# A change to a kernel

A Trainium2 kernel in raw Bass. Each change is traced through the code before it is run; then its result is given, and at the end why.

## The inputs

From the reference program:

~~~python
D_MODEL = 1024
BATCH = 1
SEQ = 512
DEPTH = 1
PLE_DIM = 256
HEAD_DIM = 64
MOBA_HEADS = 8
MOBA_BLOCK = 256
MOBA_TOPK = 3
MOBA_Q_CHUNK = 32
NSA_HEADS = 8
NSA_KV_GROUPS = 2
NSA_HPG = NSA_HEADS // NSA_KV_GROUPS
NSA_CMP_LEN = 32
NSA_CMP_STRIDE = 16
NSA_CMP_HIDDEN = 2 * HEAD_DIM
NSA_SEL_BLOCK = 64
NSA_SEL_TOPN = 16
NSA_WINDOW = 512
NSA_Q_CHUNK = 64
WIN_Q_BLOCK = 128
REL_BUCKETS = 32
REL_MAX_DIST = 128
N_ATTN_HEADS = MOBA_HEADS + NSA_HEADS
MOBA_WIDTH = MOBA_HEADS * HEAD_DIM
NSA_WIDTH = NSA_HEADS * HEAD_DIM
NSA_KV_WIDTH = NSA_KV_GROUPS * HEAD_DIM
NSA_GATE_COLS = 3 * NSA_HEADS
MERGE_COLS = 2 * D_MODEL
IN_SIZES = (MOBA_WIDTH, MOBA_WIDTH, MOBA_WIDTH, NSA_WIDTH) + (NSA_KV_WIDTH,) * 6 + (NSA_GATE_COLS, MERGE_COLS)
IN_COLS = 3 * MOBA_WIDTH + NSA_WIDTH + 6 * NSA_KV_WIDTH + NSA_GATE_COLS + MERGE_COLS
D_FF = 128 * (-(-8 * D_MODEL // (3 * 128)))
CONV_W = 3
RMS_EPS = 1e-6
SCALE = HEAD_DIM ** -0.5
kernel_name = 'hybrid_moba_nsa_convffn_ple'
~~~

The reference program's inputs, by name, type and shape:

~~~text
x: float32 [1, 512, 1024]
p: float32 [1, 1, 512, 256]
rel_bias: float32 [16, 32]
attn_norm: float32 [1, 1024]
w_in: float32 [1, 1024, 4888]
moba_q_gain: float32 [1, 64]
moba_k_gain: float32 [1, 64]
nsa_q_gain: float32 [1, 64]
nsa_k_gain: float32 [1, 3, 64]
cmp_pos_k: float32 [1, 32, 64]
cmp_w1_k: float32 [1, 2048, 128]
cmp_w2_k: float32 [1, 128, 64]
cmp_pos_v: float32 [1, 32, 64]
cmp_w1_v: float32 [1, 2048, 128]
cmp_w2_v: float32 [1, 128, 64]
w_br_moba: float32 [1, 512, 1024]
w_br_nsa: float32 [1, 512, 1024]
w_o: float32 [1, 1024, 1024]
ffn_norm: float32 [1, 1024]
w_up: float32 [1, 1024, 5632]
conv_w: float32 [1, 3, 5632]
conv_b: float32 [1, 5632]
w_down: float32 [1, 2816, 1024]
w_ple_gate: float32 [1, 1024, 1024]
w_ple: float32 [1, 256, 1024]
~~~

## The kernel

This version passes the check below. Parts that the changes do not touch are left out, as marked.

~~~python
from contextlib import ExitStack
import numpy as np
import concourse.bass as bass
from concourse import mybir
ALU = mybir.AluOpType
ACT = mybir.ActivationFunctionType
F32 = mybir.dt.float32
F32R = mybir.dt.float32r
I32 = mybir.dt.int32
AX = mybir.AxisListType.X
P = 128
S, D, DH = 512, 1024, 64
NT, KT = S // P, D // P
DFF, PLE = 2816, 256
NF = DFF // P
HM = HN = 8
GR = 2
CMP_LEN, CMP_STRIDE = 32, 16
NCMP = (S - CMP_LEN) // CMP_STRIDE + 1
CW = 384
C_MQ, C_MK, C_NQ, C_KC, C_KS, C_NG, C_MG = 0, 512, 1536, 2048, 2304, 2816, 2840
NPAIR = 8
# ... lines 23 to 32 left out
def attention_steps():
    steps, u = [], 0
    for n in range(NPAIR):
        for e in range(2):
            for br in (["own"] if n < 4 else ["slc", "win", "cmp"]):
                tiles = range(1) if br == "cmp" else range(NT)
                for i in tiles:
                    steps.append(dict(n=n, e=e, br=br, i=i, u=u, last=(i == tiles[-1]), first=False, k=0))
# ... lines 41 to 43 left out
    for t, s in enumerate(steps):
# ... lines 45 to 48 left out
def layer(nc, A, out):
    STEPS = attention_steps()
    T = len(STEPS)
# ... lines 52 to 58 stand in the diff
        return {0: 0, 5: 3, 7: 3}.get(w, 1)
    def nvec(w):
        return 2 if w in (6, 8) else 4
    W_UNITS = 9
    GATE, j = {}, 2
    for n in range(NPAIR):
        if n in (1, 3):
            for k in range(KT):
                if k:
                    GATE[first_t[n] + k - 1] = (j, range(k, k + 1) if k > 1 else range(0, 2))
# ... lines 69 to 97 left out
    LAG = 3
    VLAG = LAG + 2
# ... lines 100 to 105 left out
    for mg in range(2):
        CHUNKS += [("bra", mg, kt) for kt in range(4)] + [("brb", mg, kt) for kt in range(4)]
    for mg in range(2):
# ... lines 109 to 113 left out
    for mg in range(2):
# ... lines 115 to 119 left out
    RING = 8
# ... lines 121 to 123 left out
    win = A["w_in"].rearrange("l (k p) n -> (l k) p n", p=P)
# ... lines 125 to 136 left out
    with ExitStack() as ctx:
        def sem(n):
            return ctx.enter_context(nc.semaphore(n))
        R = ctx.enter_context(nc.sbuf_tensor("split_arena", [P, 38912], F32R))
        F = ctx.enter_context(nc.sbuf_tensor("plain_arena", [P, 14280], F32))
        PS = ctx.enter_context(nc.psum_tensor("banks", [P, 8, 512], F32))
        def r3(o, a, b):
            return R[:, o:o + a * b].rearrange("p (a b) -> p a b", a=a)
        def f3(o, a, b):
            return F[:, o:o + a * b].rearrange("p (a b) -> p a b", a=a)
        hTh, hTl = r3(0, KT, S), r3(4096, KT, S)
        Wh, Wl = r3(8192, KT, CW), r3(8192 + KT * CW, KT, CW)
        Gh, Gl = r3(14336, KT, P), r3(15360, KT, P)
        PTh = R[:, 16384:20480].rearrange("p (u j q) -> p u j q", u=2, j=NT)
        PTl = R[:, 20480:24576].rearrange("p (u j q) -> p u j q", u=2, j=NT)
# ... lines 152 to 160 stand in the diff
        W2h, W2l = r3(8192, RING, 512), r3(12288, RING, 512)
        mTh, mTl = r3(16384, KT, S), r3(20480, KT, S)
        pTh, pTl = r3(36864, 2, S), r3(37888, 2, S)
        gTh, gTl = r3(16384, NF, S), r3(16384 + NF * S, NF, S)
# ... lines 165 to 170 left out
        qkv = f3(8192, NT, CW)
# ... lines 172 to 174 left out
        ystage = F[:, 11776:12288]
# ... lines 176 to 223 left out
        skew_out = sem("skew_out")
        w1k_in = sem("w1k_in")
        y_out, g_out = sem("y_out"), sem("g_out")
        y_in = sem("y_in")
        pool_const = sem("pool_const")
# ... lines 229 to 233 left out
        cmp_hidden, cmp_out, cmp_turned = sem("cmp_hidden"), sem("cmp_out"), sem("cmp_turned")
# ... lines 235 to 245 left out
        v_hi, v_lo = sem("v_hi"), sem("v_lo")
# ... lines 247 to 252 left out
        kcn_done = sem("kcn_done")
        vc_hi, vc_lo = sem("vc_hi"), sem("vc_lo")
        kc_hi, kc_lo = sem("kc_hi"), sem("kc_lo")
# ... lines 256 to 262 stand in the diff
        w2_hi, w2_lo, chunk_done = sem("w2_hi"), sem("w2_lo"), sem("chunk_done")
        xg_in = sem("xg_in")
        sq_summed = sem("sq_summed")
# ... lines 266 to 305 left out
        def vslot(n, br):
            if n < 4:
                return n % 3
            return ((3, 1), (0, 2))[(n - 4) // 2][0 if br == "slc" else 1]
# ... lines 310 to 321 left out
        def _(sp):
            for tt in range(NT):
                sp.dma_start(xnat[:, tt, :], x_d[tt]).then_inc(x_in[tt], 16)
            def load_unit(w, kts):
                for kt in kts:
# ... lines 327 to 332 left out
                    else:
                        n = w - 5
                        sp.dma_start(raw[:, kt, 0:P], win[kt][:, C_NQ + n * P:C_NQ + (n + 1) * P]).then_inc(raw_in[kt], 16)
                        if n % 2 == 0:
# ... lines 337 to 339 left out
                            for v in range(2):
                                sp.dma_start(dst[:, v], src[:, v, :, g * DH:(g + 1) * DH]).then_inc(raw_in[kt], 16)
            def load_strips(n):
                if n >= 2:
                    sp.wait_ge(biased, last_t[n - 2] + 1)
# ... lines 345 to 352 left out
                sp.dma_start(graw[:, :, :], A["w_in"].rearrange("l (k p) n -> p (l k) n", p=P)[
                    :, :, C_MG + j * P:C_MG + (j + 1) * P]).then_inc(graw_in, 16)
            def spill_gate(j):
# ... lines 356 to 362 stand in the diff
                      (rows[8:16, 0, :], A["ffn_norm"].rearrange("l (r c) -> (l r) c", c=P)),
                      (rows[CONVB:CONVB + 44, 0, :], A["conv_b"].rearrange("l (r c) -> (l r) c", c=P)),
# ... lines 365 to 369 left out
            def load_chunk(c):
                kind, a, kt = CHUNKS[c]
                if c >= RING:
                    sp.wait_ge(w2_lo, c - RING + 1)
# ... lines 374 to 380 left out
                sp.dma_start(dst, src).then_inc(raw2_in[c % RING], 16)
# ... lines 382 to 393 left out
            for c0, part in ((0, rtab), (S, masked)):
                width = part.shape[1]
                dst = bass.AP(tensor=skew_d.tensor, offset=c0, ap=[[P * PITCH, 16], [PITCH, P], [1, width]])
                sp.dma_start(dst, part.unsqueeze(1).broadcast_to([16, P, width])).then_inc(skew_out, 16)
# ... lines 398 to 400 left out
            sp.wait_ge(cmp_hidden, 1)
            sp.dma_start(w1k, w1_d[1]).then_inc(w1k_in, 16)
            load_gate_weights(2)
            sp.wait_ge(cmp_hidden, 2)
            sp.wait_ge(skew_out, 32)
# ... lines 406 to 409 left out
            for t in range(T):
# ... lines 411 to 420 left out
                if n == NPAIR - 1 and k == 5:
                    sp.wait_ge(y_out, 16 * 7)
# ... lines 423 to 426 left out
                for j, end in gate_end.items():
                    if t == end + 1:
# ... lines 429 to 438 stand in the diff
                    sp.wait_ge(br_sum, k - 1)
                sp.dma_start(gb[:, k % 2, :], gate_d[8 + k]).then_inc(gb_in[k % 2], 16)
# ... lines 441 to 450 left out
            for c in range(6, RING):
                load_chunk(c)
            sp.wait_ge(g_out, 16 * NGATE)
            sp.wait_ge(yt_lo[0], 4)
            sp.wait_ge(yt_lo[1], 3)
# ... lines 456 to 464 stand in the diff
                if c == 18:
                    load_gates_a(1)
# ... lines 467 to 498 left out
        def _(pool):
            pool.memset(ident, 0.0).then_inc(pool_const, 1)
            pool.memset(ones, 1.0).then_inc(pool_const, 1)
            pool.memset(neg8[:, 0:1], -(DH ** -0.5)).then_inc(pool_const, 1)
# ... lines 503 to 516 stand in the diff
            def split_unit(w, kts):
                c = ucols(w)
                for kt in kts:
                    if kt % 2:
                        pool.wait_ge(w_hi, KT * w + kt + 1)
                        pool.tensor_tensor(Wl[:, kt, 0:c], raw[:, kt, 0:c], Wh[:, kt, 0:c].bitcast(F32), ALU.subtract).then_inc(w_lo[1], 1)
            def split_gate(j):
                pool.wait_ge(g_hi, j + 1)
                pool.tensor_tensor(Gl[:, 4:8, :], graw[:, 4:8, :], Gh[:, 4:8, :].bitcast(F32), ALU.subtract).then_inc(g_lo[1], 1)
            def v_low(w):
# ... lines 527 to 542 stand in the diff
                pool.wait_ge(rstd_done, w)
                if w > 1:
                    pool.wait_ge(vec_filled, vec_number(w - 1, nvec(w - 1) - 1))
                for tt in range(2):
                    i = qkv[:, tt, 0:k * DH].rearrange("p (v c) -> p v c", v=k)
                    for a in range(2):
                        ins = pool.tensor_tensor(qn[:, tt, 0:k, a * DH:(a + 1) * DH], i,
                                                 rq[:, 4 * tt:4 * tt + k].unsqueeze(2).broadcast_to([P, k, DH]), ALU.mult)
                ins.then_inc(norm_done, 1)
            def split_chunk(c):
                pool.wait_ge(w2_hi, c + 1)
                pool.tensor_tensor(W2l[:, c % RING, :], raw2[:, c % RING, :], W2h[:, c % RING, :].bitcast(F32),
                                   ALU.subtract).then_inc(w2_lo, 1)
# ... lines 556 to 595 left out
            for c in range(NC):
                if c >= 4:
                    if c == 4:
                        pool.wait_ge(gate_filled, NGATE)
                    if c < RING:
                        pool.wait_ge(yt_hi, 2 * (c - 4) + 1)
                        pool.tensor_tensor(yTl[:, 2 * (c - 4), :], ytmp[:, 2 * (c - 4), :], yTh[:, 2 * (c - 4), :].bitcast(F32),
                                           ALU.subtract).then_inc(yt_lo[0], 1)
                    split_chunk(c)
                for mg in range(1):
                    for m in range(4):
                        if mg == 0 and c == cidx[("wo", mg, KT - 1)] + 7:
# ... lines 608 to 611 left out
                            else:
                                pool.wait_ge(ssq_done, kt)
                                pool.tensor_tensor(sumsq, sumsq, sqt[:, kt % 2, :], ALU.add).then_inc(ssq_done, 1)
                if c == cidx[("ple", 1, 0)] + 7:
                    for kt in range(KT):
                        pool.wait_ge(h2_hi, kt + 1)
                        pool.tensor_tensor(h2l[:, kt, :], hst[:, kt % 2, :], h2h[:, kt, :].bitcast(F32), ALU.subtract).then_inc(h2_lo, 1)
                for mg in range(2):
                    if c == cidx[("dn", mg, NF - 1)] + 7:
                        for m in range(4):
                            kt = 4 * mg + m
                            pool.wait_ge(x2_hi, kt + 1)
                            pool.tensor_tensor(h2l[:, kt, :], x1T[:, kt, :], h2h[:, kt, :].bitcast(F32), ALU.subtract).then_inc(x2_lo, 1)
        @block.scalar
        def _(act):
            for r0, n, src in ((GQ, 1, A["moba_q_gain"]), (GQ + 1, 1, A["moba_k_gain"]), (GQ + 2, 1, A["nsa_q_gain"]),
                               (GQ + 3, 3, A["nsa_k_gain"].rearrange("l b c -> (l b) c"))):
                act.dma_start(rows[r0:r0 + n, 0, :].rearrange("r (a c) -> r a c", a=2),
                              src.unsqueeze(1).broadcast_to([n, 2, DH])).then_inc(const_in, 16)
            act.dma_start(rbt, A["rel_bias"]).then_inc(rbt_in, 16)
            for tt in (0, 1, 3):
                act.wait_ge(x_in[tt], 16)
                nc.scalar.activation(R[:, 8192 + tt * D:8192 + (tt + 1) * D], xnat[:, tt, :], ACT.Square, accum_out=ssx[:, tt:tt + 1]).then_inc(x_sq, 1)
            def take_proj(w, tt):
# ... lines 636 to 640 left out
                if w > 1 and tt == 0:
                    act.wait_ge(norm_dve, w)
                    act.wait_ge(norm_done, w)
                    if w - 1 not in (6, 8):
                        act.wait_ge(v_lo, min(w - 1, 5) if w - 1 < 7 else 6)
                nc.scalar.activation(qkv[:, tt, 0:ucols(w)], PS[:, proj_bank(w, tt), 0:ucols(w)], ACT.Copy).then_inc(qkv_done, 1)
            def w_high(w, kts):
                for kt in kts:
                    wait_unit(act, w, kt)
                    nc.scalar.activation(Wh[:, kt, 0:ucols(w)], raw[:, kt, 0:ucols(w)], ACT.Copy).then_inc(w_hi, 1)
            def squares_tile(w, tt):
# ... lines 652 to 657 left out
                nc.scalar.activation(sqt2[:, q % 2, 0:nvec(w) * DH], qkv[:, tt, 0:nvec(w) * DH], ACT.Square).then_inc(sq_done, 1)
            def squares(w):
                k = nvec(w)
                act.wait_ge(qkv_done, 4 * w + 4)
                act.wait_ge(cmp_hidden, 1)
                nc.scalar.activation(sq[:, :, 0:k * DH], qkv[:, :, 0:k * DH], ACT.Square).then_inc(sq_done, 1)
            def v_high(w):
                n = w - 1
                act.wait_ge(qkv_done, 4 * w + 4)
# ... lines 667 to 680 stand in the diff
                act.wait_ge(vec_filled, vec_number(w, x))
                kind, s, e = vec_dst(w, x)
                if kind == "q":
                    if n >= 2:
                        act.wait_ge(score, last_t[n - 2] + 1)
                    g = cst[:, GQ + (0 if n < 4 else 2):GQ + (0 if n < 4 else 2) + 1]
                    dst = QQ[:, s, e, :]
                else:
                    if n >= 2:
                        act.wait_ge(score, last_t[min(n - 2, 3)] + 1)
                    g = cst[:, GQ + 1:GQ + 2] if n < 4 else cst[:, GQ + 4 + e:GQ + 5 + e]
                    dst = Kh[:, s, e, :]
                nc.scalar.activation(dst, PS[:, vec_bank(w, x), :], ACT.Copy, scale=g).then_inc(vec_hi, 1)
# ... lines 694 to 702 left out
            def pt_high(t):
                s = STEPS[t]
                act.wait_ge(turned, t + 1)
                if s["u"] >= 2:
                    act.wait_ge(pv_done, s["u"] - 1)
                if s["br"] == "cmp":
                    nc.scalar.activation(PTh[0:32, s["u"] % 2, 0, :], PS[0:32, 4 + t % 2, :], ACT.Copy).then_inc(pt_hi, 1)
                else:
# ... lines 711 to 716 stand in the diff
                    act.wait_ge(g_out, 16 * j)
                nc.scalar.activation(gstage, PS[:, 7, :], ACT.Tanh, scale=0.5).then_inc(gate_tanh, 1)
            def split_chunk(c):
                act.wait_ge(raw2_in[c % RING], 16 * (c // RING + 1))
                if c >= RING:
                    act.wait_ge(chunk_done, c - RING + 1)
# ... lines 723 to 725 left out
                nc.scalar.activation(W2h[:, c % RING, :], raw2[:, c % RING, :], ACT.Copy).then_inc(w2_hi, 1)
            act.wait_ge(cst_turned, 3)
            nc.scalar.activation(cst[:, 0:CONVW + P + 4], PS[:, 0, 0:CONVW + P + 4], ACT.Copy).then_inc(cst_done, 1)
            act.wait_ge(cst_done, 1)
            for kt in range(KT):
                act.wait_ge(x_turned, kt + 1)
                nc.scalar.activation(hTh[:, kt, :], PS[:, turn_bank(kt), :], ACT.Copy, scale=cst[:, kt:kt + 1]).then_inc(hT_hi, 1)
# ... lines 733 to 735 left out
            nc.scalar.activation(gsig, qkv[:, :, 256:280], ACT.Tanh, scale=0.5).then_inc(gsig_tanh, 1)
            for x in range(4):
                act.wait_ge(vec_filled, x + 1)
                nc.scalar.activation(tcmp[0:DH, x, :], PS[0:DH, vec_bank(0, x), :], ACT.Copy).then_inc(tcmp_a, 1)
# ... lines 740 to 742 left out
            for kv in range(2):
                act.wait_ge(cmp_hidden, kv + 1)
# ... lines 745 to 749 left out
                    take_gate(1)
            for x in range(4):
                vec_high(1, x)
# ... lines 753 to 764 stand in the diff
                ins = nc.scalar.activation(KCh[:, g, 0:NCMP], PS[:, cmp_bank["turned"], 32 * g:32 * g + NCMP], ACT.Copy, scale=cst[:, GQ + 3:GQ + 4])
            ins.then_inc(kc_hi, 1)
            take_proj(2, 2)
            for tt in range(3):
                squares_tile(2, tt)
            for t in range(T + LAG):
                n, k, w = (STEPS[t]["n"], STEPS[t]["k"], STEPS[t]["n"] + 2) if t < T else (NPAIR, 0, 0)
# ... lines 772 to 774 left out
                for j, end in gate_end.items():
                    if t == end + 1:
                        take_gate(j)
                        if j + 1 < NGATE:
                            act.wait_ge(graw_in, 16 * (j + 2))
                            nc.scalar.activation(Gh, graw, ACT.Copy).then_inc(g_hi, 1)
# ... lines 781 to 784 left out
                if t in VEC:
                    vec_high(*VEC[t])
                if t in SPLIT:
# ... lines 788 to 793 stand in the diff
                    act.wait_ge(gate_filled, NGATE)
                    act.wait_ge(y_in, 16 * 7)
                if T - 2 <= t < T + 2:
# ... lines 797 to 804 stand in the diff
                    act.wait_ge(xs_tr, tt + 1)
                    nc.scalar.activation(x1T[:, 4 * half:4 * half + 4, P * tt:P * (tt + 1)],
                                         PS[:, b, :].rearrange("p (k q) -> p k q", k=4), ACT.Copy).then_inc(xT_done, 1)
            def conv_bias(f):
                u, q = f // 2, f % 2
                act.wait_ge(chunk_done, cidx[("up", u, KT - 1)] + 1)
                for half, (dst, sm) in enumerate(((ya, ya_bias), (yl, yl_bias))):
# ... lines 812 to 825 left out
            def g_high(f):
# ... lines 827 to 829 left out
                nc.scalar.activation(gTh[:, f, :], ya[:, f % 2, :], ACT.Copy).then_inc(gT_hi, 1)
            def take_pp(k):
# ... lines 832 to 836 left out
                nc.scalar.activation(ppst[k % 4], PS[:, k % 4, :], ACT.Copy, scale=0.5).then_inc(pp_ev, 1)
            for c in range(RING, NC + 10):
# ... lines 839 to 842 left out
                if kind == "brb" and kt == 3:
                    for m in range(4):
                        i = 4 * a + m
                        act.wait_ge(br_sum, i + 1)
                        nc.scalar.activation(mTh[:, i, :], ga[:, m, :], ACT.Copy, scale=0.5).then_inc(mT_hi, 1)
                if kind == "wo" and a == 0 and kt in (2, 4, 5):
                    take_x({2: 1, 4: 2, 5: 3}[kt])
                if kind == "wo" and a == 0 and kt == 7:
                    for k in range(2):
                        act.wait_ge(p_tr, k + 1)
                        nc.scalar.activation(pTh[:, k, :], PS[:, 4 + k, :], ACT.Copy).then_inc(pT_hi, 1)
# ... lines 854 to 863 left out
                if kind == "ple" and (a, kt) == (1, 0):
                    act.wait_ge(bc_mm, 1)
                    nc.scalar.activation(rbc, PS[:, 4, :], ACT.Copy).then_inc(bc_done, 1)
                    for i in range(KT):
                        act.wait_ge(h2_f, i + 1)
                        nc.scalar.activation(h2h[:, i, :], hst[:, i % 2, :], ACT.Copy).then_inc(h2_hi, 1)
# ... lines 870 to 904 left out
        def _(dve):
# ... lines 906 to 1011 left out
            def vec_low(w, x):
# ... lines 1013 to 1015 left out
                if kind == "q":
                    c = GQ + (0 if n < 4 else 2)
                    nc.vector.scalar_tensor_tensor(out=QQ[DH:P, s, e, :], in0=PS[DH:P, vec_bank(w, x), :], scalar=cst[DH:P, c:c + 1],
                                                   in1=QQ[DH:P, s, e, :].bitcast(F32), op0=ALU.mult, op1=ALU.subtract).then_inc(vec_lo, 1)
                else:
                    c = GQ + 1 if n < 4 else GQ + 4 + e
                    nc.vector.scalar_tensor_tensor(out=Kl[:, s, e, :], in0=PS[:, vec_bank(w, x), :], scalar=cst[:, c:c + 1],
                                                   in1=Kh[:, s, e, :].bitcast(F32), op0=ALU.mult, op1=ALU.subtract).then_inc(vec_lo, 1)
            def bias(t):
# ... lines 1025 to 1036 left out
                else:
                    link(nc.vector.memset(sc_c, BIG))
                    for q in range(NT):
                        c0 = P * (NT - 1 - q) + CMP_LEN - 1
# ... lines 1041 to 1045 left out
                    nc.vector.tensor_tensor(sc_c, sc_c, mneg_c.unsqueeze(2).broadcast_to([P, NT, 32]), ALU.subtract).then_inc(biased, 1)
# ... lines 1047 to 1068 left out
            def pt_low(t):
                s = STEPS[t]
                dve.wait_ge(pt_hi, t + 1)
                if s["br"] == "cmp":
                    nc.vector.tensor_tensor(PTl[0:32, s["u"] % 2, 0, :], PS[0:32, 4 + t % 2, :], PTh[0:32, s["u"] % 2, 0, :].bitcast(F32),
                                            ALU.subtract).then_inc(pt_lo, 1)
                else:
                    i = s["i"]
# ... lines 1077 to 1082 stand in the diff
            vec_low(1, 1)
            split_unit(2, range(4))
            vec_low(1, 2)
# ... lines 1086 to 1090 left out
            kps = PS[0:NCMP, cmp_bank["out"], 0:P]
            vps = PS[0:NCMP, cmp_bank["out"], P:2 * P].rearrange("p (g c) -> p g c", g=2)
            dve.wait_ge(skew_out, 32)
            link(nc.vector.tensor_copy(F[0:NCMP, 13600:13728], kps))
            ksb = F[0:NCMP, 13600:13728].rearrange("p (g c) -> p g c", g=2)
            link(nc.vector.tensor_tensor(kcn[0:NCMP, :, 0:DH], ksb, ksb, ALU.mult))
            link(nc.vector.reduce_sum(s_k[0:NCMP, :], kcn[0:NCMP, :, 0:DH], AX))
            rsqrt(st[0:NCMP, 84:86], s_k[0:NCMP, :], 1.0 / DH, 2, NCMP)
            for a in range(2):
                ins = nc.vector.tensor_tensor(kcn[0:NCMP, :, a * DH:(a + 1) * DH], ksb,
                                              st[0:NCMP, 84:86].unsqueeze(2).broadcast_to([NCMP, 2, DH]), ALU.mult)
                if a == 0:
# ... lines 1103 to 1113 stand in the diff
                                                     in1=KCh[:, g, 0:NCMP].bitcast(F32), op0=ALU.mult, op1=ALU.subtract)
            ins.then_inc(kc_lo, 1)
            for tt in range(3):
                sums(2, tt)
            for t in range(T + LAG):
                n, k, w = (STEPS[t]["n"], STEPS[t]["k"], STEPS[t]["n"] + 2) if t < T else (NPAIR, 0, 0)
# ... lines 1120 to 1130 left out
                if T - 2 <= t < T + 1:
                    m = 2 * (t - T + 2) + 1
                    dve.wait_ge(yt_hi, m + 1)
                    nc.vector.tensor_tensor(yTl[:, m, :], ytmp[:, m, :], yTh[:, m, :].bitcast(F32), ALU.subtract).then_inc(yt_lo[1], 1)
# ... lines 1135 to 1137 left out
                    vec_low(*VEC[t])
                if t < T:
                    if t in SPLIT:
# ... lines 1141 to 1155 stand in the diff
                    dve.wait_ge(ga_in[m], 16 * (mg + 1))
                    nc.vector.scalar_tensor_tensor(out=ga[:, m, :], in0=ga[:, m, :], scalar=1.0, in1=PS[:, m, :],
                                                   op0=ALU.add, op1=ALU.mult).then_inc(brA_done, 1)
                for m in range(4):
                    i = 4 * mg + m
                    dve.wait_ge(chunk_done, cidx[("brb", mg, 3)] + 1)
                    dve.wait_ge(gb_in[i % 2], 16 * (i // 2 + 1))
                    dve.wait_ge(brA_done, i + 1)
                    nc.vector.scalar_tensor_tensor(out=gb[:, i % 2, :], in0=gb[:, i % 2, :], scalar=1.0, in1=PS[:, 4 + m, :],
                                                   op0=ALU.add, op1=ALU.mult).then_inc(brB_done, 1)
                    dve.wait_ge(brB_done, i + 1)
                    nc.vector.tensor_tensor(ga[:, m, :], ga[:, m, :], gb[:, i % 2, :], ALU.add).then_inc(br_sum, 1)
                for m in range(4):
                    i = 4 * mg + m
                    dve.wait_ge(mT_hi, i + 1)
                    nc.vector.scalar_tensor_tensor(out=mTl[:, i, :], in0=ga[:, m, :], scalar=0.5, in1=mTh[:, i, :].bitcast(F32),
                                                   op0=ALU.mult, op1=ALU.subtract).then_inc(mT_lo, 1)
            for k in range(2):
                dve.wait_ge(pT_hi, k + 1)
                nc.vector.tensor_tensor(pTl[:, k, :], PS[:, 4 + k, :], pTh[:, k, :].bitcast(F32), ALU.subtract).then_inc(pT_lo, 1)
            dve.wait_ge(xT_done, 8)
            for mg in range(2):
                for m in range(4):
                    i = 4 * mg + m
                    dve.wait_ge(chunk_done, cidx[("wo", mg, KT - 1)] + 1)
                    nc.vector.tensor_tensor(x1T[:, i, :], PS[:, i, :], x1T[:, i, :], ALU.add).then_inc(x1_done, 1)
# ... lines 1182 to 1186 left out
            nc.vector.tensor_tensor(sumsq, sumsq, sqt[:, 0, :], ALU.add).then_inc(sq_summed, 1)
# ... lines 1188 to 1198 left out
            for u in range(NF // 2):
                for q in range(2):
                    f = 2 * u + q
                    for half, (dst, sb_, sm) in enumerate(((ya, ya_bias, ya_conv), (yl, yl_bias, yl_conv))):
# ... lines 1203 to 1207 left out
                        nc.vector.scalar_tensor_tensor(out=dst[:, f % 2, 2:S], in0=PS[:, b, 0:S - 2], scalar=cst[:, CONVW + col:CONVW + 1 + col],
                                                       in1=dst[:, f % 2, 2:S], op0=ALU.mult, op1=ALU.add).then_inc(sm, 1)
# ... lines 1210 to 1214 left out
                for q in range(2):
                    f = 2 * u + q
                    dve.wait_ge(gT_hi, f + 1)
                    nc.vector.tensor_tensor(gTl[:, f, :], ya[:, f % 2, :], gTh[:, f, :].bitcast(F32), ALU.subtract).then_inc(gT_lo, 1)
            for mg in range(2):
                for m in range(4):
                    i = 4 * mg + m
                    dve.wait_ge(chunk_done, cidx[("dn", mg, NF - 1)] + 1)
                    nc.vector.tensor_tensor(x1T[:, i, :], PS[:, 4 * mg + m, :], x1T[:, i, :], ALU.add).then_inc(x2_done, 1)
                for tt in range(NT):
                    dve.wait_ge(x2_tr, 4 * mg + tt + 1)
# ... lines 1226 to 1237 left out
        def _(pe):
            def three(o, ah, al, bh, bl, first, last):
                nc.tensor.matmul(o, ah, bh, start=first, stop=False)
                nc.tensor.matmul(o, ah, bl, start=False, stop=False)
                return nc.tensor.matmul(o, al, bh, start=False, stop=last)
# ... lines 1243 to 1256 left out
            def project(w, tt, kts=range(KT)):
# ... lines 1258 to 1264 left out
                for kt in kts:
                    wait_weights(pe, w, kt)
                    pe.wait_ge(hT_lo, kt + 1)
                    t_ = slice(P * tt, P * (tt + 1))
# ... lines 1269 to 1298 left out
            def compress(kv):
# ... lines 1300 to 1307 left out
                ins.then_inc(cmp_hidden, 1)
# ... lines 1309 to 1345 left out
            def turn_probs(t):
                s = STEPS[t]
                pe.wait_ge(scaled, t + 1)
                if t == 0:
                    pe.wait_ge(vc_lo, 1)
# ... lines 1351 to 1354 left out
                if s["br"] == "cmp":
# ... lines 1356 to 1358 left out
                    for j in range(s["i"] + 1):
                        ins = nc.tensor.transpose(PS[:, 4 + t % 2, P * j:P * (j + 1)], prob[:, t % 4, P * j:P * (j + 1)], ident)
                ins.then_inc(turned, 1)
# ... lines 1362 to 1388 stand in the diff
            turn_consts()
            for kt in range(4, KT):
# ... lines 1391 to 1464 left out
            for c in range(NC):
# ... lines 1466 to 1489 left out
                if kind == "bra":
                    pe.wait_ge(yt_lo[kt % 2], kt // 2 + 1)
                    act_h, act_l = yTh[:, kt, :], yTl[:, kt, :]
# ... lines 1493 to 1497 left out
                        pe.wait_ge(brA_done, 4)
                elif kind == "brb":
# ... lines 1500 to 1507 stand in the diff
                        if a:
                            pe.wait_ge(xT_done, 2)
                        else:
                            pe.wait_ge(pt_lo, T)
                elif kind == "wo":
# ... lines 1513 to 1552 left out
                last = kt == {"bra": 3, "brb": 3, "wo": KT - 1, "ple": 1, "up": KT - 1, "dn": NF - 1, "pg": KT - 1}[kind]
                wh, wl = W2h[:, c % RING, :], W2l[:, c % RING, :]
                for m in (0, 1, 3, 2) if kind == "brb" else range(4):
                    cs = slice(P * m, P * (m + 1))
# ... lines 1557 to 1563 stand in the diff
                        ins = three(PS[:, b, :], ah[:, kt, cs], al[:, kt, cs], wh, wl, kt == 0, last)
                    else:
                        ins = three(PS[:, b0 + m, :], wh[:, cs], wl[:, cs], act_h, act_l, kt == 0, last)
                ins.then_inc(chunk_done, 1)
            pe.wait_ge(w2_lo, NC)
            for tt in range(NT):
                for kt in range(KT):
                    w_ = cidx[("pg", 1, kt)] % RING
                    cs = slice(P * tt, P * (tt + 1))
                    ins = three(PS[:, 4 + tt, :], h2h[:, kt, cs], h2l[:, kt, cs], W2h[:, w_, :], W2l[:, w_, :], kt == 0, kt == KT - 1)
# ... lines 1574 to 1591 left out
~~~

## The check

Each version is built for the chip and then run in the instruction-level simulator with its race detector on. The run must end, and the outputs must be finite and agree with the reference within bounds. A version can fail by a data race, a semaphore race, a deadlock, NaN or inf, wrong values, a read of memory that it has not written, or a refusal by the build. The simulator fills memory that was never written with NaN and refuses most reads of bytes that still belong to an earlier tile.

## Change 1, to the kernel above

~~~diff
--- before.py
+++ after.py
@@ -52,7 +52,8 @@
     first_t = [next(t for t, s in enumerate(STEPS) if s["n"] == n) for n in range(NPAIR)]
     last_t = [max(t for t, s in enumerate(STEPS) if s["n"] == n) for n in range(NPAIR)]
     NSTEP = [last_t[n] - first_t[n] + 1 for n in range(NPAIR)]
-    unit_last_t = {s["u"]: t for t, s in enumerate(STEPS) if s["last"]}
+    head_last = {2 * n + e: max(t for t, s in enumerate(STEPS) if (s["n"], s["e"]) == (n, e)) for n in range(NPAIR) for e in range(2)}
+    head_first_u = {h: min(s["u"] for s in STEPS if 2 * s["n"] + s["e"] == h) for h in range(2 * NPAIR)}
     def ucols(w):
         return 2 * P + 24 if w == 0 else (P if w in (6, 8) else CW)
     def udmas(w):
@@ -152,9 +153,8 @@
         QQ = R[:, 24576:26624].rearrange("p (s e q) -> p s e q", s=2, e=2)
         Kh = R[:, 26624:28672].rearrange("p (s e q) -> p s e q", s=2, e=2)
         Kl = R[:, 28672:30720].rearrange("p (s e q) -> p s e q", s=2, e=2)
-        Vh = R[:, 30720:33792].rearrange("p (s t c) -> p s t c", s=4, t=NT)
-        Vl = R[:, 33792:36864].rearrange("p (s t c) -> p s t c", s=4, t=NT)
-        VCh, VCl = r3(36864, 2, 192), r3(37248, 2, 192)
+        VV = R[:, 30720:34816].rearrange("p (s t e h c) -> p s t e h c", s=4, t=NT, e=2, h=2)
+        VC = R[:, 36864:37120].rearrange("p (g h c) -> p g h c", g=2, h=2)
         KCh, KCl = r3(37632, 2, 32), r3(37696, 2, 32)
         yTh, yTl = r3(0, KT, S), r3(4096, KT, S)
         h2h, h2l = r3(0, KT, S), r3(4096, KT, S)
@@ -256,7 +256,7 @@
         score, biased, exped, scaled = sem("score"), sem("biased"), sem("exped"), sem("scaled")
         turned, pt_hi, pt_lo = sem("turned"), sem("pt_hi"), sem("pt_lo")
         pv_done = sem("pv_done")
-        y_evac = sem("y_evac")
+        y_half, y_evac = sem("y_half"), sem("y_evac")
         chain = sem("dve_chain")
         yt_hi, yt_lo = sem("yt_hi"), [sem("yt_lo_even"), sem("yt_lo_odd")]
         raw2_in = [sem(f"raw2_in{k}") for k in range(RING)]
@@ -356,7 +356,7 @@
                 sp.wait_ge(gate_tanh, j + 1)
                 sp.dma_start(gate_d[j], gstage).then_inc(g_out, 16)
             def spill_y(n):
-                sp.wait_ge(y_evac, n + 1)
+                sp.wait_ge(y_evac, 2 * n + 2)
                 sp.dma_start(y_d[n], ystage).then_inc(y_out, 16)
             cw = A["conv_w"].rearrange("l w (r c) -> (l w r) c", c=P)
             blocks = [(rows[0:8, 0, :], A["attn_norm"].rearrange("l (r c) -> (l r) c", c=P)),
@@ -429,10 +429,12 @@
                         spill_gate(j)
                         if j + 2 < NGATE:
                             load_gate_weights(j + 2)
-            def load_gates_a(mg):
-                for m in range(4):
+            def load_gates_a(mg, ms=range(4)):
+                for m in ms:
                     if mg:
                         sp.wait_ge(mT_lo, m + 1)
+                    elif m == 3:
+                        sp.wait_ge(yt_lo[1], 4)
                     sp.dma_start(ga[:, m, :], gate_d[4 * mg + m]).then_inc(ga_in[m], 16)
             def load_gate_b(k):
                 if k >= 2:
@@ -456,9 +458,11 @@
             load_x(0)
             for k in range(2):
                 load_gate_b(k)
-            load_gates_a(0)
+            load_gates_a(0, range(3))
             for c in range(RING, NC):
                 load_chunk(c)
+                if c == RING + 1:
+                    load_gates_a(0, range(3, 4))
                 if c == 15:
                     load_gate_b(2)
                     load_gate_b(3)
@@ -503,14 +507,12 @@
             pool.wait_ge(pool_const, 1)
             pool.affine_select(out=ident, in_=ident, compare_op=ALU.not_equal, fill=1.0, base=0,
                                pattern=[[-1, P]], channel_multiplier=1).then_inc(pool_const, 1)
-            for t_ in (Vh, Vl):
-                pool.memset(t_[:, :, :, DH:2 * DH].bitcast(F32), 0.0).then_inc(pool_const, 1)
-            for t_ in (VCh, VCl, KCh, KCl):
-                pool.memset(t_.bitcast(F32), 0.0).then_inc(pool_const, 1)
+            for o, width in ((36864, 256), (37632, 64), (37696, 64)):
+                pool.memset(R[:, o:o + width].bitcast(F32), 0.0).then_inc(pool_const, 1)
             pool.memset(rtab, BIG).then_inc(pool_const, 1)
             pool.memset(masked, BIG).then_inc(pool_const, 1)
             pool.wait_ge(rbt_in, 16)
-            pool.wait_ge(pool_const, 12)
+            pool.wait_ge(pool_const, 9)
             for b, (lo, hi) in enumerate(bucket_edges()):
                 ins = pool.tensor_scalar(rtab[:, S - hi:S - lo], rbt[:, b:b + 1].broadcast_to([16, hi - lo]), -1.0, None, ALU.mult)
             ins.then_inc(rtab_done, 1)
@@ -527,16 +529,14 @@
                 n = w - 1
                 pool.wait_ge(v_hi, w if n <= 4 else 6)
                 if n < 4:
-                    o = Vl[:, vslot(n, "own")].rearrange("p t (a c) -> p t a c", a=3)[:, :, 0:3:2, :]
-                    hi = Vh[:, vslot(n, "own")].rearrange("p t (a c) -> p t a c", a=3)[:, :, 0:3:2, :]
-                    i = qkv[:, :, 256:384].rearrange("p t (a c) -> p t a c", a=2)
-                    pool.tensor_tensor(o, i, hi.bitcast(F32), ALU.subtract).then_inc(v_lo, 1)
+                    i = qkv[:, :, 256:384].rearrange("p t (e c) -> p t e c", e=2)
+                    v = VV[:, vslot(n, "own")]
+                    pool.tensor_tensor(v[:, :, :, 1, :], i, v[:, :, :, 0, :].bitcast(F32), ALU.subtract).then_inc(v_lo, 1)
                 else:
                     for b in range(2):
-                        s = vslot(n, ("slc", "win")[b])
-                        for a in (0, 2):
-                            ins = pool.tensor_tensor(Vl[:, s, :, a * DH:(a + 1) * DH], qkv[:, :, 256 + b * DH:256 + (b + 1) * DH],
-                                                     Vh[:, s, :, a * DH:(a + 1) * DH].bitcast(F32), ALU.subtract)
+                        v = VV[:, vslot(n, ("slc", "win")[b])]
+                        ins = pool.tensor_tensor(v[:, :, 0, 1, :], qkv[:, :, 256 + b * DH:256 + (b + 1) * DH],
+                                                 v[:, :, 0, 0, :].bitcast(F32), ALU.subtract)
                     ins.then_inc(v_lo, 1)
             def normalise(w):
                 k = nvec(w)
@@ -667,14 +667,13 @@
                 if n < 4:
                     if n == 3:
                         act.wait_ge(pv_done, 2)
-                    o = Vh[:, vslot(n, "own")].rearrange("p t (a c) -> p t a c", a=3)[:, :, 0:3:2, :]
-                    nc.scalar.activation(o, qkv[:, :, 256:384].rearrange("p t (a c) -> p t a c", a=2), ACT.Copy).then_inc(v_hi, 1)
+                    nc.scalar.activation(VV[:, vslot(n, "own"), :, :, 0, :], qkv[:, :, 256:384].rearrange("p t (e c) -> p t e c", e=2),
+                                         ACT.Copy).then_inc(v_hi, 1)
                 else:
                     act.wait_ge(pv_done, 4 if n == 4 else 8)
                     for b in range(2):
-                        s = vslot(n, ("slc", "win")[b])
-                        for a in (0, 2):
-                            ins = nc.scalar.activation(Vh[:, s, :, a * DH:(a + 1) * DH], qkv[:, :, 256 + b * DH:256 + (b + 1) * DH], ACT.Copy)
+                        ins = nc.scalar.activation(VV[:, vslot(n, ("slc", "win")[b]), :, 0, 0, :], qkv[:, :, 256 + b * DH:256 + (b + 1) * DH],
+                                                   ACT.Copy)
                     ins.then_inc(v_hi, 1)
             def vec_high(w, x):
                 n = w - 1
@@ -711,6 +710,14 @@
                     i = s["i"]
                     nc.scalar.activation(PTh[:, s["u"] % 2, 0:i + 1, P * i:P * (i + 1)],
                                          PS[:, 4 + t % 2, 0:P * (i + 1)].rearrange("p (j q) -> p j q", j=i + 1), ACT.Copy).then_inc(pt_hi, 1)
+            def fold_head(h):
+                own, other = (slice(0, DH), slice(DH, P)) if h % 2 == 0 else (slice(DH, P), slice(0, DH))
+                act.wait_ge(pv_done, STEPS[head_last[h]]["u"] + 1)
+                if h == 0:
+                    act.wait_ge(skew_out, 32)
+                elif h > 1:
+                    act.wait_ge(y_out, 16 * (h // 2))
+                nc.scalar.activation(ystage[own, :], PS[other, 6, :], ACT.Copy).then_inc(y_half, 1)
             def take_gate(j):
                 act.wait_ge(gate_filled, j + 1)
                 if j > 0:
@@ -753,12 +760,9 @@
             take_proj(2, 0)
             act.wait_ge(cmp_out, 1)
             vps = PS[0:NCMP, cmp_bank["out"], P:2 * P].rearrange("p (g c) -> p g c", g=2)
-            act.wait_ge(pool_const, 12)
+            act.wait_ge(pool_const, 9)
             act.wait_ge(kcn_done, 1)
-            for g in range(2):
-                for a in (0, 2):
-                    ins = nc.scalar.activation(VCh[0:NCMP, g, a * DH:(a + 1) * DH], vps[:, g, :], ACT.Copy)
-            ins.then_inc(vc_hi, 1)
+            nc.scalar.activation(VC[0:NCMP, :, 0, :], vps, ACT.Copy).then_inc(vc_hi, 1)
             take_proj(2, 1)
             act.wait_ge(cmp_turned, 1)
             for g in range(2):
@@ -788,6 +792,8 @@
                     w_high(*SPLIT[t])
                 if t in VALUES and VALUES[t] not in (6, 8):
                     v_high(VALUES[t])
+                if t - VLAG in head_last.values():
+                    fold_head(2 * STEPS[t - VLAG]["n"] + STEPS[t - VLAG]["e"])
                 if t in EARLY:
                     split_chunk(EARLY[t])
                 if t == T - 2:
@@ -797,8 +803,9 @@
                     for m in range(2 * (t - T + 2), min(2 * (t - T + 2) + 2, 7)):
                         nc.scalar.activation(yTh[:, m, :], ytmp[:, m, :], ACT.Copy).then_inc(yt_hi, 1)
                     split_chunk(4 + t - T + 2)
-            act.wait_ge(pv_done, STEPS[-1]["u"] + 1)
-            nc.scalar.activation(yTh[:, 7, :], PS[:, 6, :], ACT.Copy).then_inc(yt_hi, 1)
+            fold_head(2 * NPAIR - 1)
+            act.wait_ge(y_evac, 2 * NPAIR)
+            nc.scalar.activation(yTh[:, 7, :], ystage, ACT.Copy).then_inc(yt_hi, 1)
             def take_x(tt):
                 for half in range(2):
                     b = (4 + 2 * (tt % 2)) + half
@@ -1077,6 +1084,10 @@
                     nc.vector.tensor_tensor(PTl[:, s["u"] % 2, 0:i + 1, P * i:P * (i + 1)],
                                             PS[:, 4 + t % 2, 0:P * (i + 1)].rearrange("p (j q) -> p j q", j=i + 1),
                                             PTh[:, s["u"] % 2, 0:i + 1, P * i:P * (i + 1)].bitcast(F32), ALU.subtract).then_inc(pt_lo, 1)
+            def fold_head(h):
+                own = slice(0, DH) if h % 2 == 0 else slice(DH, P)
+                dve.wait_ge(y_half, h + 1)
+                nc.vector.tensor_tensor(ystage[own, :], PS[own, 6, :], ystage[own, :], ALU.add).then_inc(y_evac, 1)
             rstd(1)
             normalise(1)
             vec_low(1, 0)
@@ -1103,11 +1114,7 @@
                     link(ins)
             ins.then_inc(kcn_done, 1)
             dve.wait_ge(vc_hi, 1)
-            for g in range(2):
-                for a in (0, 2):
-                    ins = nc.vector.tensor_tensor(VCl[0:NCMP, g, a * DH:(a + 1) * DH], vps[:, g, :],
-                                                  VCh[0:NCMP, g, a * DH:(a + 1) * DH].bitcast(F32), ALU.subtract)
-            ins.then_inc(vc_lo, 1)
+            nc.vector.tensor_tensor(VC[0:NCMP, :, 1, :], vps, VC[0:NCMP, :, 0, :].bitcast(F32), ALU.subtract).then_inc(vc_lo, 1)
             dve.wait_ge(kc_hi, 1)
             for g in range(2):
                 ins = nc.vector.scalar_tensor_tensor(out=KCl[:, g, 0:NCMP], in0=PS[:, cmp_bank["turned"], 32 * g:32 * g + NCMP], scalar=cst[:, GQ + 3:GQ + 4],
@@ -1141,15 +1148,11 @@
                         w_low(*SPLIT[t])
                     if t in NORM:
                         rstd(NORM[t])
-                    if n > 0 and k == VLAG - 1:
-                        dve.wait_ge(pv_done, STEPS[last_t[n - 1]]["u"] + 1)
-                        if n > 1:
-                            dve.wait_ge(y_out, 16 * (n - 1))
-                        else:
-                            dve.wait_ge(cmp_hidden, 2)
-                        nc.vector.tensor_copy(ystage, PS[:, 6, :]).then_inc(y_evac, 1)
+                    if t - VLAG in head_last.values():
+                        fold_head(2 * STEPS[t - VLAG]["n"] + STEPS[t - VLAG]["e"])
+            fold_head(2 * NPAIR - 1)
             dve.wait_ge(yt_hi, 8)
-            nc.vector.tensor_tensor(yTl[:, 7, :], PS[:, 6, :], yTh[:, 7, :].bitcast(F32), ALU.subtract).then_inc(y_evac, 1)
+            nc.vector.tensor_tensor(yTl[:, 7, :], ystage, yTh[:, 7, :].bitcast(F32), ALU.subtract).then_inc(yt_lo[1], 1)
             for mg in range(2):
                 for m in range(4):
                     dve.wait_ge(chunk_done, cidx[("bra", mg, 3)] + 1)
@@ -1362,27 +1365,29 @@
             def values(t):
                 s = STEPS[t]
                 n, e, u = s["n"], s["e"], s["u"]
+                head = 2 * n + e
                 pe.wait_ge(pt_lo, t + 1)
-                opening = u == STEPS[first_t[n]]["u"]
-                closing = t == last_t[n]
+                opening = u == head_first_u[head]
+                closing = t == head_last[head]
                 if opening:
                     pe.wait_ge(v_lo, min(n + 1, 5) if n < 6 else 6)
                     if n == 0:
                         pe.wait_ge(qkv_done, 4 * 2 + 2)
-                    if n > 0:
-                        pe.wait_ge(y_evac, n)
-                c0 = 0 if e == 0 else DH
+                    if head > 0:
+                        pe.wait_ge(y_evac, head)
                 if s["br"] == "cmp":
                     pe.wait_ge(vc_lo, 1)
-                    g = (n - 4) // 2
-                    ins = three(PS[:, 6, :], VCh[0:32, g, c0:c0 + P], VCl[0:32, g, c0:c0 + P], PTh[0:32, u % 2, 0, :], PTl[0:32, u % 2, 0, :],
-                                False, closing)
-                else:
-                    vs = vslot(n, s["br"])
-                    for j in (reversed(range(NT)) if closing else range(NT)):
+                    v = VC[:, (n - 4) // 2].rearrange("p h c -> p (h c)")
+                    nc.tensor.matmul(PS[:, 6, :], v, PTh[:, u % 2, 0, :], start=False, stop=False)
+                    ins = nc.tensor.matmul(PS[:, 6, :], v, PTl[:, u % 2, 0, :], start=False, stop=closing)
+                else:
+                    v = VV[:, vslot(n, s["br"]), :, e if n < 4 else 0].rearrange("p t h c -> p t (h c)")
+                    nc.tensor.matmul(PS[:, 6, :], v[:, 0, :], PTh[:, u % 2, 0, :], start=opening, stop=False)
+                    for j in range(1, NT):
                         q = slice(P * j, S)
-                        ins = three(PS[:, 6, q], Vh[:, vs, j, c0:c0 + P], Vl[:, vs, j, c0:c0 + P], PTh[:, u % 2, j, q], PTl[:, u % 2, j, q],
-                                    opening and j == 0, closing and j == 0)
+                        nc.tensor.matmul(PS[:, 6, q], v[:, j, :], PTh[:, u % 2, j, q], start=False, stop=False)
+                        nc.tensor.matmul(PS[:, 6, q], v[:, j, :], PTl[:, u % 2, j, q], start=False, stop=False)
+                    ins = nc.tensor.matmul(PS[:, 6, :], v[:, 0, :], PTl[:, u % 2, 0, :], start=False, stop=closing)
                 ins.then_inc(pv_done, 1)
             for kt in range(4):
                 turn_input(kt)
@@ -1500,8 +1505,7 @@
                     if kt < 3:
                         pe.wait_ge(yt_lo[kt % 2], 2 + kt // 2 + 1)
                     else:
-                        pe.wait_ge(y_evac, 8)
-                        pe.wait_ge(yt_hi, 8)
+                        pe.wait_ge(yt_lo[1], 4)
                     act_h, act_l = yTh[:, 4 + kt, :], yTl[:, 4 + kt, :]
                     b0 = 4
                     if kt == 0:
@@ -1557,7 +1561,7 @@
                     if kind == "ple" and a == 1 and kt == 0:
                         pe.wait_ge(pp_ev, m + 1)
                     if kind == "brb" and a == 0 and kt == 0 and m == 2:
-                        pe.wait_ge(y_evac, 8)
+                        pe.wait_ge(y_evac, 2 * NPAIR)
                     if kind in ("ple", "pg"):
                         ah, al = (pTh, pTl) if kind == "ple" else (h2h, h2l)
                         b = m
~~~

### Trace

1. The hunks in order.
- Tables: `unit_last_t` goes; `head_last` and `head_first_u` arrive, indexed by head 2n+e.
- Arena: `VV` (R 30720–34816) replaces Vh/Vl; `VC` (36864–37120) replaces VCh/VCl.
- Semaphores: `y_half` is new and `y_evac` now counts heads.
- SP: `spill_y` waits `2 * n + 2`; `ga[:, 3]` is loaded later, behind `yt_lo[1]` 4.
- Pool: three memsets instead of six, thresholds 12→9; `v_low` in the new layout.
- ACT: `v_high`, new `fold_head`, `VC` write, last yTh from `ystage`.
- DVE: new `fold_head`, `VC` low part, last yTl, with `yt_lo[1]` in place of `y_evac`.
- PE: `values` per head in bank 6; brb waits.

2. Tables. Does a head form one closed run? The printed loops go n, e, br, i, so pair 0 has heads at t 0–3 and 4–7, and pair 4 starts at u=8 with slc 8, win 9, cmp 10 for e=0. `head_first_u[8]` is 8, and `head_last[8]` is the cmp step. Lines 41–43 and 45–48 are left out; on the printed order, heads do not interleave. Whether a left-out line still names `unit_last_t` cannot be seen; no printed one does.

3. Sizes. VV: 4·4·2·2·64 = 4096, giving 34816 exactly. VC: 2·2·64 = 256, giving 37120, below KCh at 37632. Stationary `v[:, j, :]` is 128 contiguous columns, high part then low part.

4. Arithmetic. With stationary [vh|vl], rows 0–63 of bank 6 collect vh·(ph+pl) and rows 64–127 vl·(ph+pl). Their sum contains all three old terms plus the tiny vl·pl. For an even head, ACT copies PS[64:128] to ystage[0:64] and DVE adds PS[0:64]. For an odd head, ACT copies PS[0:64] to ystage[64:128] and DVE adds PS[64:128]. Each head therefore lands in its own half, whichever half is copied.

5. Accumulation flags. On opening, the first matmul covers `PS[:, 6, :]`, 512 columns × 128 partitions, with start true. The j=1..3 pieces and PTl j=0 follow with start false. Win and cmp units of the same head have start false and add. By the Trainium skill's PSUM page, the opening one clears the bank over its written quadrants. No other group is open in bank 6, because the next opening waits for `y_evac`.

6. Cmp contraction now spans 128 partitions, while `pt_high` writes only `PTh[0:32]`. Are rows 32–127 unwritten or NaN? At u=10, slot 0 holds u=8, a slc unit whose four tiles wrote j=0 for q 0–511 on all partitions; PTl likewise. At u=13, slot 1 holds u=11. Those values are finite. VC rows 31–127 are zero from the memset of 36864, width 256. ACT waits `pool_const` 9 before its VC write, and the chain vc_hi → vc_lo reaches PE. The product is zero. Overwriting by u+2 waits `pv_done` u+1, after this unit.

7. `pool_const`. ident 1, ones 2, neg8 3, affine 4, three memsets 7, rtab 8, masked 9. The count is 9, matching both printed waits. Values up to 4 keep their meaning for any left-out early wait. A left-out wait above 9 cannot be excluded, but none is printed.

8. V reuse. n=3 goes to slot 0 after `pv_done` 2 (units 0, 1). n=4 goes to slots 3 and 1 after 4 (slot 1 was pair 1, units 2, 3). n=6 goes to slots 0 and 2 after 8 (slot 0 was pair 3, units 6, 7). For n≥4, writer and reader both use e index 0. For n<4, `v[:, :, :, 0, :]` and `[..., 1, :]` write both e, and PE reads e. `v_lo` follows `v_hi`, so both h halves are written before PE. The dropped zero columns are no longer read.

9. The fold as a bank matter. ACT reads bank 6 after `pv_done` of the head's last unit. DVE reads it after `y_half` h+1, so the two reads cannot overlap. PE's next opening waits `y_evac` = head: head 1 waits 1, head 8 waits 8, head 15 waits 15. Could PE write bank 6 before both reads? No, because the DVE add that gives `y_evac` follows the ACT copy. The DVE add has one PSUM input and one SBUF input, both starting on the same partition. ACT's shift between partitions 0 and 64 is an ordinary start-address pair; the Vector page's held() rule treats differing input and output quadrants as a matter of timing, and for ACT the Trainium skill does not say more.

10. `ystage` lifetime. h=0 waits `skew_out` 32; the removed DVE wait on `cmp_hidden` 2 is carried by ACT's own earlier `act.wait_ge(cmp_hidden, kv + 1)` for kv=1. h=1 writes the other half on the same queue. h=2 and 3 wait `y_out` 16, h=14 and 15 wait 112. Spill n waits 2n+2: 2, 4, …, 14. No two spills are in flight together, since spill n+1 needs folds that wait for spill n. So no `y_out` wait can be met by a mixture of increments.

11. Deadlock. The fold sits at t = head_last+5: heads 0, 1, 2 at 8, 12, 16. Old DVE code waited on the same `pv_done` at `k == VLAG - 1`, also last+5, and the next opening unit ends four steps later, as across pairs. New is ACT waiting there. Does DVE need ACT work after ACT's fold to give pt_lo of the head's last step? In the same iteration only the EARLY split and the tail follow ACT's fold; vec_high, w_high and v_high precede it. DVE's fold follows vec_low, w_low and rstd. Spill 0 is needed by ACT at t=16; the printed k == 5 wait for all seven spills puts the last of them no later than k=5 of the last pair, so spill 0 likely comes no later than k=5 of the next pair, t=13 here. The exact PE lag is left out. The chain runs backward in time and finds no cycle.

12. Loop limits. ACT's loop reaches t−VLAG = T−3. Head 14 ends at T−10 and folds at T−5, inside DVE's `if t < T`. Head 15 is folded after both loops. Sixteen `y_half` and sixteen `y_evac` result.

13. Tail. ACT waits `y_evac` 16, copies `ystage` to yTh 7, making `yt_hi` 8. DVE subtracts and makes `yt_lo[1]` 4 (m=1, 3, 5 gave three). brb kt=3 waits 4, which covers high and low. Bank 6 in brb is guarded by `y_evac` 16 at m == 2.

14. `ga[:, 3]`. SP loads chunks 8 and 9, then waits `yt_lo[1]` 4, then resumes at 10. Does yt 7 need chunk 10 or later? Its chain is pv_done, the two folds, and ACT splits up to chunk 4+3 = 7; none does. DVE first wants ga after bra, and PE's first chunks are in the ring. All readers of `ystage` finish before that load. Where gb and xnat lie is left out. The fourth ga row's new wait is consistent with it starting at 11776, which is the address of `ystage`.

15. Weighing. No failure follows from the printed lines. The riskiest new access is the full-partition cmp read of PTh/PTl, closed by the zeroed VC rows and the finite earlier unit in the same slot. Next is the two-engine reading of bank 6, closed by `dve.wait_ge(y_half, h + 1)` and `pe.wait_ge(y_evac, head)`. The residual risk is unseen scheduling and aliasing around ACT's new wait. The forecast is a pass.

Verdict before the run: it passes the check (chance of passing: 85 in 100).

### Result

The version passed the check. It also gave the right result on a Trainium2 chip.

## Why change 1 passed

A near version failed with a data race:

~~~text
RaceCondition: Single-core race (core 0)
WRITE(plain_arena) without proper synchronization with prior op WRITE(plain_arena) that updates ga_in3 to 16, but this WRITE only waited on ga_in3 >= 0. The prior op is SDMA packets on HWDGE queue of SP (qSPDynamicHW) engines 0,1,2,3,4,5,6,7,8,9,10,11,12,13,14,15 (#191 on engine 0).
Prior Instruction I-381 :  SP DMACopy out=[dt.float32@plain_arena_set+11776:[[14280, 128], [1, 512]]] in=[dt.float32@gates_set+196608:[[512, 128], [1, 512]]] queue=qSPDynamicHW mode=Copy oob_is_err=True cce_op=AluOpType.bypass single_packet=False ant_dge_precooked=True  update:S[ga_in3]+=16
[cut]
~~~

From that version to this one:

~~~diff
--- before.py
+++ after.py
@@ -430,8 +430,10 @@
                         if j + 2 < NGATE:
                             load_gate_weights(j + 2)
-            def load_gates_a(mg):
-                for m in range(4):
+            def load_gates_a(mg, ms=range(4)):
+                for m in ms:
                     if mg:
                         sp.wait_ge(mT_lo, m + 1)
+                    elif m == 3:
+                        sp.wait_ge(yt_lo[1], 4)
                     sp.dma_start(ga[:, m, :], gate_d[4 * mg + m]).then_inc(ga_in[m], 16)
             def load_gate_b(k):
@@ -457,7 +459,9 @@
             for k in range(2):
                 load_gate_b(k)
-            load_gates_a(0)
+            load_gates_a(0, range(3))
             for c in range(RING, NC):
                 load_chunk(c)
+                if c == RING + 1:
+                    load_gates_a(0, range(3, 4))
                 if c == 15:
                     load_gate_b(2)
~~~

The most exposed place is `ystage`, `F[:, 11776:12288]`. The message prints the `ga_in3` load as `plain_arena_set+11776` with 512 columns, so `ga[:, 3]` has the same bytes.

In the old kernel the last pair bypassed `ystage`: it was read straight from `PS[:, 6, :]`. Now `fold_head(2 * NPAIR - 1)` on ACT and on DVE writes `ystage`, and both tail operations, into `yTh[:, 7, :]` and `yTl[:, 7, :]`, read it.

SP's earlier waits, `yt_lo[0]` 4 and `yt_lo[1]` 3, cover m = 0 to 6 only, so nothing kept the gate load behind head 15. The near version called `load_gates_a(0)` there. Its message has a later write with no wait on `ga_in3` after I-381. That write is cut; likely it is head 15's ACT copy or DVE add, since head 14's folds precede those waits.

This version holds m = 3 at `sp.wait_ge(yt_lo[1], 4)`. The fourth increment is on the last DVE subtract, which follows `y_evac` 16 and `yt_hi` 8, so every write and read of the last fold is done. That increment needs no chunk beyond 7, and the wait sits after chunk 9, so it closes no cycle in the printed lines. The rule, that a write needs a semaphore order with an SP DMA's write of the same bytes, comes from the message.

The trace in hindsight. The forecast was right. Step 14 decided it: it matched the fourth `ga` row with `ystage` at 11776 and tied the load to `yt_lo[1]` 4; step 13 gives the count, m = 1, 3, 5 and then 7. No step that the verdict rests on is false, but step 9 misstates held(): it compares a Vector instruction's input quadrants with those of the last read, and its output quadrant with that of the last write, not its input with its output. Step 14 inferred the alias, as the definition of `ga` is left out; the message now prints the address. Step 15 ranked the cmp read first and left this place out of its riskiest two, although the near version broke here. Steps 2 and 11 rested on left-out lines: the step order, any stale use of `unit_last_t`, and where SP spills. The pass settles these for the simulator, and the separate chip run gave the right result.

To carry over. When a change gives a staging buffer one more use at the end of a loop, check every tensor on the same bytes and make its next load wait for an increment made by the last new reader, not by the one before it.
